# A change to a kernel

A Trainium2 kernel in raw Bass. Each change is traced through the code before it is run; then its result is given, and at the end why.

## The inputs

From the reference program:

~~~python
D_MODEL = 1024
BATCH = 1
SEQ = 1024
DEPTH = 1
DEC_BATCH = 1
DEC_SEQ = 64
PAST_LEN = 512
CHUNK = 64
EPS = 1e-6
BRANCH_W = D_MODEL // 2
GLA_HEADS = 4
GLA_DK = BRANCH_W // 8
GLA_DV = BRANCH_W // GLA_HEADS
GLA_LOWRANK = 16
GLA_TAU = 16.0
GDN_HEADS = 4
GDN_DK = BRANCH_W // GDN_HEADS
GDN_DV = BRANCH_W // GDN_HEADS
CONV_W = 4
S5_WIDTH = BRANCH_W
S5_GROUP = 16
S5_GROUPS = S5_WIDTH // S5_GROUP
S5_STATE = 64
GLA_QK = GLA_HEADS * GLA_DK
GLA_V = GLA_HEADS * GLA_DV
GDN_QK = GDN_HEADS * GDN_DK
GDN_V = GDN_HEADS * GDN_DV
GDN_CONV_CH = 2 * GDN_QK + GDN_V
IN_SIZES = (GLA_QK, GLA_QK, GLA_V, GLA_V, GLA_LOWRANK, GDN_CONV_CH, GDN_HEADS, GDN_HEADS, GDN_V, S5_WIDTH)
D_IN = 2 * GLA_QK + 2 * GLA_V + GLA_LOWRANK + GDN_CONV_CH + 2 * GDN_HEADS + GDN_V + S5_WIDTH
MOE_GROUPS = 4
EXPERTS_PER_GROUP = 4
N_EXPERTS = MOE_GROUPS * EXPERTS_PER_GROUP
TOP_K = 2
D_FF_EXPERT = D_MODEL // 4
kernel_name = 'hybrid_gla_gdn_s5_hmoe_streaming_step'
~~~

The reference program's inputs, by name, type and shape:

~~~text
x_prompt: float32 [1, 1024, 1024]
x_sample: float32 [1, 64, 1024]
c_prompt: float32 [1, 1024]
c_sample: float32 [1, 1024]
state_gla: float32 [1, 1, 4, 64, 128]
state_gdn: float32 [1, 1, 4, 128, 128]
cache_gdn_conv: float32 [1, 1, 3, 1536]
state_s5_re: float32 [1, 1, 32, 64]
state_s5_im: float32 [1, 1, 32, 64]
norm1_w: float32 [1, 1024]
norm2_w: float32 [1, 1024]
final_norm_w: float32 [1024]
w_ada: float32 [1, 1024, 6144]
b_ada: float32 [1, 6144]
w_in: float32 [1, 1024, 4120]
w_alpha_up: float32 [1, 16, 256]
b_alpha: float32 [1, 256]
gla_norm_w: float32 [1, 128]
conv_w: float32 [1, 4, 1536]
gdn_a_log: float32 [1, 4]
gdn_dt_bias: float32 [1, 4]
gdn_norm_w: float32 [1, 128]
s5_a_re: float32 [1, 32, 64]
s5_a_im: float32 [1, 32, 64]
s5_log_dt: float32 [1, 32]
s5_b_re: float32 [1, 32, 64, 16]
s5_b_im: float32 [1, 32, 64, 16]
s5_c_re: float32 [1, 32, 16, 64]
s5_c_im: float32 [1, 32, 16, 64]
s5_d: float32 [1, 512]
w_glu: float32 [1, 512, 512]
b_glu: float32 [1, 512]
w_br_a: float32 [1, 512, 1024]
w_br_b: float32 [1, 512, 1024]
w_br_c: float32 [1, 512, 1024]
w_gate: float32 [1, 1024, 3072]
b_gate: float32 [1, 3072]
w_out: float32 [1, 1024, 1024]
w_route_group: float32 [1, 1024, 4]
b_route_group: float32 [1, 4]
w_route_expert: float32 [1, 1024, 16]
b_route_expert: float32 [1, 16]
w_exp_gate: float32 [1, 16, 1024, 256]
w_exp_up: float32 [1, 16, 1024, 256]
w_exp_down: float32 [1, 16, 256, 1024]
~~~

## The kernel

This version passes the check below. Parts that the changes do not touch are left out, as marked.

~~~python
import math
from contextlib import ExitStack
import numpy as np
import concourse.bass as bass
import concourse.mybir as mybir
F32 = mybir.dt.float32
I32 = mybir.dt.int32
U32 = mybir.dt.uint32
ALU = mybir.AluOpType
ACT = mybir.ActivationFunctionType
AX = mybir.AxisListType
P = 128
D = 1024
KD = D // P
# ... lines 15 to 17 left out
NT = 9
# ... lines 19 to 55 left out
def stage_front(nc, g, d, out):
    with ExitStack() as ctx:
# ... lines 58 to 65 left out
        before = sb("before", [P, 2, PAIRS, NB + 2])
# ... lines 67 to 73 left out
        mix_space = g.mix[:].rearrange("p k t -> p (k t)")
# ... lines 75 to 186 left out
        ps = [ctx.enter_context(nc.psum_tensor(f"fr_ps{b}", [P, 512], F32)) for b in range(8)]
# ... lines 188 to 310 left out
        def _(pe):
# ... lines 312 to 319 left out
            def modulation(k):
                pe.wait_ge(slab_in[k % NSLAB], 16 * (k // NSLAB + 1))
                for c in range(4):
                    row, bank = MOD[c]
                    last = nc.tensor.matmul(ps[6 + bank][row:row + 2, :], c_silu[:, k], slabs[k % NSLAB][:, 512 * c:512 * c + 512],
                                            start=k == 0, stop=k == KD - 1, skip_group_check=True)
# ... lines 326 to 347 left out
            for h in range(2):
                for r in range(2):
                    for t in range(4):
                        last = nc.tensor.matmul(ps[3][ST * h:ST * h + ST, 256 * r + 64 * t:256 * r + 64 * t + 64], c_nat[:, r, t], picks[:, h],
                                                start=r == 0 and t == 0, stop=r == 1 and t == 3, skip_group_check=True)
# ... lines 353 to 384 left out
            for q in range(8):
# ... lines 386 to 388 left out
                for a in range(4):
                    pair, h = 4 * (q // 2) + a, q % 2
                    rows = slice(ST * h, ST * h + ST)
                    for r in range(2):
                        last = nc.tensor.matmul(lag_ps[:, a], b_pow[rows, r, pair, LB - 1, :], g.s5_c_pow[rows, r, pair, 0:LB, :],
                                                start=a == 0 and r == 0, stop=a == 3 and r == 1, skip_group_check=True)
# ... lines 395 to 410 left out
            for p in range(PAIRS):
                if p >= 4:
                    pe.wait_ge(v_done, p - 3)
                for r in range(2):
                    for h in range(2):
                        last = nc.tensor.matmul(ps[4 + p % 4][ST * h:ST * h + ST, NB * r:NB * r + NB],
                                                g.s5_b_cols[:, r, p, ST * h:ST * h + ST], u_cols[:, 2 * p + h],
                                                start=r == 0, stop=r == 1, skip_group_check=True)
                last.then_inc(v_psum, 1)
            def late(k):
                if k >= 0:
                    pe.wait_ge(late_in, 16 * (k + 1))
                for c in range(8):
# ... lines 424 to 428 left out
                    last = nc.tensor.matmul(ps[4 + bank][row:row + 2, :], w, rhs, start=k < 0, stop=k == KD - 1, skip_group_check=True)
# ... lines 430 to 442 left out
            for q, (p0, p1) in enumerate(ROUNDS):
# ... lines 444 to 446 left out
                elif q == 3:
                    pe.wait_ge(late_done, 8)
                elif q:
                    pe.wait_ge(y_done, 2 * (q - 1))
                banks = ps[Y_BANK[q]], ps[Y_BANK[q] + 1]
                for h in range(2):
                    for a, p in enumerate(range(p0, p1)):
                        nc.tensor.matmul(banks[h][:, NB * a:NB * a + NB], g.s5_toeplitz[:, 2 * p + h].rearrange("p l c -> p (l c)"),
                                         u_cols[:, 2 * p + h], start=a == 0, stop=False, skip_group_check=True)
                for a, p in enumerate(range(p0, p1)):
                    for r in range(2):
                        for h in range(2):
                            rows = slice(ST * h, ST * h + ST)
                            last = nc.tensor.matmul(banks[h][:, NB * a:NB * a + NB],
                                                    g.s5_c_pow[rows, r, p, 1:LB + 1, :].rearrange("p l c -> p (l c)"),
                                                    before[rows, r, p, 0:NB], start=False, stop=p == p1 - 1 and r == 1, skip_group_check=True)
# ... lines 463 to 471 left out
        def _(act):
# ... lines 473 to 483 left out
            def unload(i):
                act.wait_ge(x_turned, i + 1)
                nc.scalar.activation(g.h[:, 0:4, P * i:P * i + P], ps[2 * (i % 2)][:].rearrange("p (k t) -> p k t", k=4), ACT.Copy).then_inc(raw_low, 1)
            act.wait_ge(ident_made, 3)
            square(0)
            for i in range(1, NT):
                square(i)
                unload(i - 1)
            unload(NT - 1)
# ... lines 493 to 520 left out
            def gates(j):
                for n, (at, width) in enumerate(PIECES):
                    act.wait_ge(gate_psum, 3 * j + n + 1)
                    nc.scalar.activation(g.mix[:, j, at:at + width], ps[n][:, 0:width], ACT.Sigmoid, bias=b_gate[:, j:j + 1]).then_inc(gate_done, 1)
# ... lines 525 to 550 left out
        def _(dve):
# ... lines 552 to 571 left out
            def unload(i):
                dve.wait_ge(x_turned, i + 1)
                nc.vector.tensor_copy(g.h[:, 4:8, P * i:P * i + P], ps[2 * (i % 2) + 1][:].rearrange("p (k t) -> p k t", k=4)).then_inc(raw_high, 1)
            normalise(0)
            for i in range(1, NT):
                normalise(i)
                unload(i - 1)
            dve.wait_ge(rows_s5_in, 96)
            nc.vector.tensor_copy(rows_s5[32:48].rearrange("p (h s) -> p h s", h=2), step_rows.unsqueeze(2).broadcast_to([PAIRS, 2, ST])).then_inc(step_spread, 1)
            unload(NT - 1)
# ... lines 582 to 741 left out
def stage_glu(nc, g, d):
    with ExitStack() as ctx:
# ... lines 744 to 751 left out
        ps = [ctx.enter_context(nc.psum_tensor(f"glu_ps{b}", [P, 512], F32)) for b in range(8)]
# ... lines 753 to 803 left out
        def _(dve):
# ... lines 805 to 811 left out
            def mix(n):
                l0, l1 = STRIPES[n]
                at, width = piece(n)
                for j in range(KD):
                    q = KD * n + j
                    dve.wait_ge(br_psum, q + 1)
                    to = g.mix[:, j].rearrange("p (b l) -> p l b", l=LB)[:, l0:l1]
# ... lines 819 to 821 left out
            mix(0)
            glu(2)
            mix(1)
            mix(2)
QW = TOK // 4
KH = KD // 2
# ... lines 828 to 831 left out
class Pairs:
# ... lines 833 to 838 left out
    def weights(self, group, name, k):
        if name[0] == "s":
            return self.s[int(name[1]) - 1][:, k]
        return self.raw[group % 2][int(name[2]) - 1][:, KH * (int(name[1]) - 1) + k]
    def moving(self, g, r, name, k):
# ... lines 844 to 846 left out
        return g.h[:, KH * (int(name[1]) - 1) + k, at:at + QW]
# ... lines 848 to 851 left out
def pairs_sums_of_h(nc, dve, g, m):
    def b(half, n):
        return g.h[:, KH * half:KH * half + KH, 0:TOK].rearrange("p k (r n c) -> p n k r c", r=2, n=2)[:, n]
# ... lines 855 to 861 left out
def pairs_sums_of_weights(nc, dve, m, group):
# ... lines 863 to 867 left out
    nc.vector.tensor_tensor(s1, two[:, 0:KH], two[:, KH:], ALU.add).then_inc(m.s_step, 1)
    nc.vector.tensor_tensor(s3, one[:, 0:KH], two[:, 0:KH], ALU.subtract).then_inc(m.s_step, 1)
    dve.wait_ge(m.s_step, 4 * group - 3)
    nc.vector.tensor_tensor(s2, s1, one[:, 0:KH], ALU.subtract).then_inc(m.s_step, 1)
    dve.wait_ge(m.s_step, 4 * group - 1)
    nc.vector.tensor_tensor(s4, one[:, KH:], s2, ALU.subtract).then_inc(m.s_step, 1)
def pairs_tensor(nc, pe, g, m, group, r):
    R = ROUNDS_G * (group - 1) + r
# ... lines 876 to 878 left out
    for name, a, b, start in PRODUCTS:
# ... lines 880 to 889 left out
        for k in range(KH):
            last = nc.tensor.matmul(m.bank[name][:, 0:QW], m.weights(group, a, k), m.moving(g, r, b, k), start=start and k == 0, stop=k == KH - 1,
                                    skip_group_check=True)
# ... lines 893 to 902 left out
def pairs_scalar(nc, act, m, bias, group, r):
    R = ROUNDS_G * (group - 1) + r
# ... lines 905 to 919 left out
def pairs_vector(nc, dve, g, m, group, r):
    R = ROUNDS_G * (group - 1) + r
# ... lines 922 to 941 left out
    for o, (name, tile, quarter) in enumerate(OUTPUTS):
        at, j = 2 * QW * r + QW * quarter, 2 * group + tile
        now, mix = m.out(R, name), g.mix[:, j, at:at + QW]
# ... lines 945 to 948 left out
        nc.vector.tensor_tensor(mix, mix, now, ALU.add).then_inc(m.add, 1)
def stage_gla(nc, g, d, out):
    with ExitStack() as ctx:
# ... lines 952 to 994 left out
        ps = [ctx.enter_context(nc.psum_tensor(f"gla_ps{b}", [P, 512], F32)) for b in range(8)]
# ... lines 996 to 1003 left out
        m = Pairs(sem, gate_ps + (ps[2],), br_ps + (ps[3],),
# ... lines 1005 to 1008 left out
                  t=[space[:, KD * QW * q:KD * QW * (q + 1)].rearrange("p (k r c) -> p k r c", k=KH, r=2) for q in range(4)],
                  s=[sums_w[:, KH * P * q:KH * P * (q + 1)].rearrange("p (k c) -> p k c", k=KH) for q in range(4)],
# ... lines 1011 to 1172 left out
        def _(dve):
# ... lines 1174 to 1228 left out
            for j in range(2):
                for n, (at, width) in enumerate(PIECES):
# ... lines 1231 to 1233 left out
                    mix, gate = g.mix[:, j, at:at + width], merge_gate[n][:, 0:width]
                    nc.vector.tensor_tensor(gate, gate, br_ps[n][:, 0:width], ALU.mult).then_inc(merge_added, 1)
                    dve.wait_ge(merge_added, q + 1)
                    nc.vector.tensor_tensor(mix, mix, gate, ALU.add).then_inc(merge_done, 1)
# ... lines 1238 to 1242 left out
        def _(pe):
            def product(q):
# ... lines 1245 to 1250 left out
                for k in range(KD):
                    if kind == "a":
                        at, width = PIECES[n]
                        rows = slice(32 * (k % 4), 32 * (k % 4) + 32)
                        last = nc.tensor.matmul(ps[q % 4][rows, 0:width], w_aa[:, k], g.h[:, k, at:at + width], start=k < 4, stop=k >= KD - 4,
                                                skip_group_check=True)
# ... lines 1257 to 1281 left out
            def attention(i):
# ... lines 1283 to 1291 left out
                for half in range(2):
                    rows = slice(GDK * half, GDK * half + GDK)
                    for a in range(2):
                        last = nc.tensor.matmul(ps[2 + half][:, P * a:P * a + P], k_all[rows, a, tile], q_all[rows, a, tile],
                                                start=a == 0, stop=a == 1, skip_group_check=True)
                    last.then_inc(att_psum, 1)
            attention(0)
            for i in range(NT):
                b = i % 2
                pe.wait_ge(k_rows_done, i + 1)
                for c in chunks_of(i):
# ... lines 1303 to 1305 left out
                    for a in range(2):
                        for half in range(2):
                            h = 2 * a + half
                            last = nc.tensor.matmul(ps[4 + c][GDK * half:GDK * half + GDK, DV * a:DV * a + DV],
                                                    k_rows[tok, b, GDK * h:GDK * h + GDK], g.gla_v[tok, i, DV * h:DV * h + DV],
                                                    start=a == 0, stop=a == 1, skip_group_check=True)
# ... lines 1312 to 1315 left out
                for h in range(HEADS):
                    a, half = h // 2, h % 2
                    nc.tensor.matmul(o_bank(i, half)[:, DV * a:DV * a + DV], att[:, b, h], g.gla_v[:, i, DV * h:DV * h + DV],
                                     start=a == 0, stop=False, skip_group_check=True)
                for c in chunks_of(i):
# ... lines 1321 to 1323 left out
                    for h in range(HEADS):
                        a, half = h // 2, h % 2
                        rows = slice(GDK * half, GDK * half + GDK)
                        last = nc.tensor.matmul(o_bank(i, half)[CHUNK * c:CHUNK * c + CHUNK, DV * a:DV * a + DV],
                                                q_all[rows, a, P * i + CHUNK * c:P * i + CHUNK * c + CHUNK], state_mid[rows, c, a],
                                                start=False, stop=True, skip_group_check=True)
# ... lines 1330 to 1370 left out
def stage_gdn_in(nc, g, d, out):
    with ExitStack() as ctx:
# ... lines 1373 to 1406 left out
        ps = [ctx.enter_context(nc.psum_tensor(f"cv_ps{b}", [P, 512], F32)) for b in range(8)]
# ... lines 1408 to 1414 left out
        m = Pairs(sem, ps[0:2] + [ps[2], ps[3]], (),
                  raw=[[g.cv_w(b) for b in range(2)], [g.gdn_qk[:, 6 + b, 0:KD * P].rearrange("p (k c) -> p k c", k=KD) for b in range(2)]],
                  w_br=(), t=[x[:, KD * QW * q:KD * QW * (q + 1)].rearrange("p (k r c) -> p k r c", k=KH, r=2) for x in (branch_space, v_space) for q in range(2)],
                  s=[v_cols[:, q // 2, KH * P * (q % 2):KH * P * (q % 2 + 1)].rearrange("p (k c) -> p k c", k=KH) for q in range(4)],
                  p1=g.gdn_spare[:], v=g.gdn_spare[:], sets=())
        def plain(j):
            return j if j < 2 else j - len(PAIRED)
# ... lines 1422 to 1430 left out
        def raw_complete(queue, j):
# ... lines 1432 to 1434 left out
            else:
                queue.wait_ge(raw_done, 4 * (plain(j) + 1))
        @block.sync
        def _(sp):
# ... lines 1439 to 1452 left out
            for j in range(V0, NCV):
                if j < V0 + 2:
                    sp.wait_ge(m.prod, 28)
                else:
                    sp.wait_ge(psum, 3 * plain(j - 1))
# ... lines 1458 to 1463 left out
        def _(pool):
# ... lines 1465 to 1476 left out
            def mask(m):
# ... lines 1478 to 1480 left out
                elif m <= 4:
# ... lines 1482 to 1487 left out
                elif m <= 7:
# ... lines 1489 to 1491 left out
                elif m == 8:
                    nc.gpsimd.memset(g.gdn_state[:], 0.0)
                elif m == 9:
# ... lines 1495 to 1509 left out
        def _(pe):
# ... lines 1511 to 1522 left out
            def lengths(heads):
# ... lines 1524 to 1526 left out
                for n, (at, width) in enumerate(PIECES):
                    for a, j in enumerate(heads):
                        last = nc.tensor.matmul(narrow_ps[n][32 * a:32 * a + 32, 0:width], pick[:, j], squares[:, j % 3, at:at + width],
                                                start=j < 3, stop=False, skip_group_check=True)
                last.then_inc(sq_psum, 1)
            def rates():
                pe.wait_ge(ba_loaded, 16)
                for n, (at, width) in enumerate(PIECES):
                    for k in range(KD):
                        a = k % 3
                        last = nc.tensor.matmul(narrow_ps[n][32 * a:32 * a + 32, 0:width], w_ba[:, k], g.h[:, k, at:at + width],
                                                start=False, stop=k >= KD - 3, skip_group_check=True)
                    last.then_inc(narrow_psum, 1)
            def turn_narrow():
                pe.wait_ge(narrow_out, 3)
                pe.wait_ge(folds, 2)
                for i in range(NT):
                    last = nc.tensor.matmul(narrow_ps[1][:, NARROW * i:NARROW * i + NARROW], narrow_cols[:, P * i:P * i + P], fold[:],
                                            start=i == 0, stop=i == NT - 1, skip_group_check=True)
                last.then_inc(narrow_turned, 1)
            def product(j):
                pe.wait_ge(w_loaded[j % 2], 16 * (plain(j) // 2 + 1))
                for n, (at, width) in enumerate(PIECES):
                    if j == V0:
                        pe.wait_ge(*((low_done, 6), (m.sums, 26), (m.sums, 29))[n])
                    elif j:
                        pe.wait_ge(raw_done, 4 * (plain(j) - 1) + n + (2 if n == 2 else 1))
# ... lines 1554 to 1560 left out
            def pair_products(group, r):
                R = 2 * (group - 1) + r
# ... lines 1563 to 1566 left out
                for name, a, b, start in PRODUCTS:
                    if r == 0 and a[0] == "s":
                        m.s_ready(pe, group, a)
                    if start:
                        if R:
                            pe.wait_ge(*dict(x=(low_done, R), z2=(m.sums, 5 * R), y=(m.sums, 5 * R - 4), z1=(m.sums, 5 * R - 1))[name])
                        elif name != "z2":
# ... lines 1574 to 1576 left out
                    for k in range(KH):
                        last = nc.tensor.matmul(m.bank[name][:, 0:QW], m.weights(group, a, k), m.moving(g, r, b, k), start=start and k == 0, stop=k == KH - 1,
                                                skip_group_check=True)
# ... lines 1580 to 1599 left out
        def _(act):
# ... lines 1601 to 1616 left out
            def copy_piece(j, n):
                at, width = PIECES[n]
                act.wait_ge(psum, 3 * plain(j) + n + 1)
# ... lines 1620 to 1688 left out
        def _(dve):
# ... lines 1690 to 1785 left out
            dve.wait_ge(raw_done, 4 * plain(last) + 2)
# ... lines 1787 to 1794 left out
def stage_gdn(nc, g, d, out):
    with ExitStack() as ctx:
# ... lines 1797 to 1834 left out
        ps = [ctx.enter_context(nc.psum_tensor(f"gd_ps{b}", [P, HEADS, P], F32)) for b in range(8)]
# ... lines 1836 to 2060 left out
        def _(pe):
            def product(bank, lhs, rhs, done):
                for h in range(HEADS):
                    last = nc.tensor.matmul(ps[bank][:, h], lhs(h), rhs(h), start=h == 0, stop=h == HEADS - 1,
                                            skip_group_check=True)
                last.then_inc(S[done], 1)
            def corners(to, lhs, rhs, done, start=True, cs=(0, 1)):
                for h in range(HEADS):
                    for c in cs:
                        last = nc.tensor.matmul(to[rows(c), h], lhs(h, c), rhs(h, c), start=start and h == 0, stop=h == HEADS - 1,
                                                skip_group_check=True)
# ... lines 2072 to 2078 left out
            def gate(i, q):
# ... lines 2080 to 2086 left out
                for k in range(*SHARES[share]):
                    last = nc.tensor.matmul(gate_ps[:, 0:width], w_gate[:, c % 2, k], g.h[:, k, at:at + width], start=k == 0, stop=k == KD - 1,
                                            skip_group_check=True)
# ... lines 2090 to 2092 left out
            for q, m in enumerate((g.upto[:], g.after[:], g.row_sel[:, 0:P], g.row_sel[:, P:2 * P])):
                last = nc.tensor.matmul(ps[0][:].rearrange("p h t -> p (h t)")[:, NG_ * q:NG_ * q + NG_], m, flat_g,
                                        start=q == 0, stop=False, skip_group_check=True)
            for c in range(2):
                last = nc.tensor.matmul(ps[0][:].rearrange("p h t -> p (h t)")[rows(1 - c), NG_ * 4:NG_ * 5], g.upto[:, rows(c)], flat_g,
                                        start=False, stop=True, skip_group_check=True)
            last.then_inc(S["pre_psum"], 1)
            def decay(i):
# ... lines 2101 to 2106 left out
                for c in range(2):
                    last = nc.tensor.matmul(pair(3)[rows(c), 1].rearrange("p h t -> p (h t)"), masks[rows(c), 0],
                                            steps[rows(c)].rearrange("p h t -> p (h t)"), start=False, stop=True, skip_group_check=True)
# ... lines 2110 to 2129 left out
            def solve(i, c):
# ... lines 2131 to 2147 left out
                for h in range(HEADS):
                    nc.tensor.matmul(ps[5][rows(1 - c), h], q_all[:, h, chunk(i, c)], s[:, h], start=h == 0, stop=h == HEADS - 1, skip_group_check=True)
                    last = nc.tensor.matmul(ps[4][rows(c), h], wk[b][:, h, rows(c)], s[:, h], start=False, stop=h == HEADS - 1, skip_group_check=True)
# ... lines 2151 to 2172 left out
            for i in range(NT):
# ... lines 2174 to 2219 left out
                for h in range(HEADS):
                    for c, bank in enumerate((2, 0)):
                        last = nc.tensor.matmul(pair(bank)[:, 0, h], k_in[i % 2][rows(c), h], solve_t[i % 2][rows(c), h], start=h == 0,
                                                stop=h == HEADS - 1, skip_group_check=True)
# ... lines 2224 to 2228 left out
def stage_out_merge(nc, g, d):
    with ExitStack() as ctx:
# ... lines 2231 to 2234 left out
        sums_space = sb("sums", [P, 4 * KH * P + KD * QW])
# ... lines 2236 to 2249 left out
        ps = [ctx.enter_context(nc.psum_tensor(f"go_ps{b}", [P, 512], F32)) for b in range(8)]
# ... lines 2251 to 2254 left out
        t_spaces = [sums_space[:, 4 * KH * P:], g.rows_space[:, 0:KD * QW], g.rows_space[:, KD * QW:2 * KD * QW], g.rows_space[:, 2 * KD * QW:3 * KD * QW]]
        m = Pairs(sem, gate_ps + [ps[6]], br_ps + [ps[7]],
# ... lines 2257 to 2259 left out
                  t=[t[:, 0:KD * QW].rearrange("p (k r c) -> p k r c", k=KH, r=2) for t in t_spaces],
                  s=[sums_space[:, KH * P * q:KH * P * (q + 1)].rearrange("p (k c) -> p k c", k=KH) for q in range(4)],
# ... lines 2262 to 2380 left out
        def _(dve):
# ... lines 2382 to 2403 left out
            for j in range(2):
                for n, (at, width) in enumerate(PIECES):
                    q = 3 * j + n
                    dve.wait_ge(mix_gate_done, q + 1)
                    dve.wait_ge(br_psum, q + 1)
                    mix, now = g.mix[:, j, at:at + width], mix_gate[n][:, 0:width]
                    nc.vector.tensor_tensor(now, now, br_ps[n][:, 0:width], ALU.mult).then_inc(added, 1)
                    dve.wait_ge(added, q + 1)
                    nc.vector.tensor_tensor(mix, mix, now, ALU.add).then_inc(mixed, 1)
            dve.wait_ge(turned, NT)
            for group in range(1, KD // 2):
                for r in range(2):
                    pairs_vector(nc, dve, g, m, group, r)
LANES = 2
SUB = P // LANES
SUBS = 50
SLOTS = SUBS // LANES
RING = 4
XS = SLOTS * P
LIST = 32
NL = NG + NE
def gather_slot(nc, g, s):
    nc.gpsimd.indirect_dma_start(g.x_rows[:, s % 2], None, g.h2_dram,
                                 bass.IndirectOffsetOnAxis(ap=g.row_token[:, s:s + 1], axis=0)).then_inc(g.x_loaded[s % 2], 16)
def tiles_of(t):
    return t[:].rearrange("p k t -> p (k t)").rearrange("p (i c) -> p i c", i=NT)
def stage_project(nc, g, d):
    with ExitStack() as ctx:
        def sb(name, shape):
            return ctx.enter_context(nc.sbuf_tensor("pj_" + name, shape, F32))
        def sem(name):
            return (g.kept if name in SOFTWARE_DMA else ctx).enter_context(nc.semaphore("pj_" + name))
        w, rows, norm_row, w_route, b_route = g.w_out, g.mod_rows, g.norm_row, g.w_route, g.b_route
        token_i = ctx.enter_context(nc.sbuf_tensor("pj_token_i", [P, NT], I32))
        place_i = ctx.enter_context(nc.sbuf_tensor("pj_place_i", [P, P], I32))
        h2 = sb("h2", [P, 3, D])
        h2t = sb("h2t", [P, 2, KD, P])
        branch_sum = sb("branch_sum", [P, 2, D])
        t_sums = sb("t_sums", [P, 4, KH, 512])
        p1 = sb("p1", [P, 512])
        ssq = sb("ssq", [P, NT])
        std = sb("std", [P, NT])
        rstd = sb("rstd", [P, NT])
        logits = sb("logits", [P, 2, P])
        S = {n: sem(n) for n in ("pads scale added ssq std rstd scaled h2 stored0 stored1 stored2 "
                                 "proj_psum gated turned h2t logit_psum logit_out logit_turned made set_up picked "
                         "prod p1_done sums t_step s_step").split()}
        S.update(w_loaded=g.w_out_loaded, rows_loaded=g.rows_loaded, route_loaded=g.route_loaded)
        x_loaded = [sem(f"x_tile{i}") for i in range(NT)]
        stored = [S["stored0"], S["stored1"], S["stored2"]]
        ps = [ctx.enter_context(nc.psum_tensor(f"pj_ps{b}", [P, 512], F32)) for b in range(8)]
        block = ctx.enter_context(nc.Block())
        x1 = tiles_of(g.h)
        bank = {n: ps[b] for b, n in enumerate(("x", "y", "z1", "z2"))}
        s_sums = [g.mix[:, KH * (q % 2):KH * (q % 2) + KH, P * (q // 2):P * (q // 2) + P] for q in range(4)]
        S_ORDER, T_ORDER = ("s1", "s3", "s2", "s4"), ("t3", "t1", "t2", "t4")
        PLAIN, PAIR_TILES = (0, 1, NT - 1), ((2, 3), (4, 5), (6, 7))
        AHEAD = 3
        def tokens_of(i, half):
            return g.mix[:, KH * (half - 1):KH * half, P * i:P * i + P]
        @block.sync
        def _(sp):
            for i in range(NT - 1):
                sp.dma_start(x1[:, i, :], d["x_prompt"][0, P * i:P * i + P, :]).then_inc(x_loaded[i], 16)
            sp.dma_start(x1[0:DEC, NT - 1, :], d["x_sample"][0]).then_inc(x_loaded[NT - 1], 16)
            for i in range(NT):
                n = P if i < NT - 1 else DEC
                sp.wait_ge(S["h2"], i + 1)
                sp.dma_start(g.h2_dram[P * i:P * i + n, :], h2[0:n, i % 3]).then_inc(stored[i % 3], 16)
            for s in stored:
                sp.wait_ge(s, 48)
        @block.gpsimd
        def _(pool):
            nc.gpsimd.memset(g.not_before, 0.0).then_inc(S["made"], 1)
            pool.wait_ge(S["made"], 1)
            nc.gpsimd.affine_select(out=g.not_before, in_=g.not_before, compare_op=ALU.is_gt, fill=-1.0, base=0,
                                    pattern=[[1, P]], channel_multiplier=-1).then_inc(S["made"], 1)
            pool.wait_ge(S["made"], 2)
            nc.gpsimd.iota(token_i[:], pattern=[[P, NT]], base=0, channel_multiplier=1).then_inc(S["made"], 1)
            pool.wait_ge(S["made"], 3)
# ... lines 2484 to 2497 stand in the diff
                    return s_sums[int(name[1]) - 1][:, k]
                return tokens_of(PAIR_TILES[pair][int(name[2]) - 1], int(name[1]))[:, k]
            def moving(name, k):
                if name[0] == "t":
                    return t_sums[:, int(name[1]) - 1, k]
                return w[:, KH * (int(name[1]) - 1) + k, 512 * (int(name[2]) - 1):512 * int(name[2])]
            def products(pair, part):
                for name, a, b, start in PRODUCTS[part]:
                    if a[0] == "s":
                        pe.wait_ge(S["s_step"], 4 * pair + S_ORDER.index(a) + 1)
                    if b[0] == "t":
                        pe.wait_ge(S["t_step"], T_ORDER.index(b) + 1)
                    if start:
                        if pair == 0:
                            pe.wait_ge(S["gated"], {"x": 1, "y": 2, "z1": 3, "z2": 4}[name])
                        elif name == "x":
                            pe.wait_ge(S["gated"], 4 * pair + 2)
                        else:
                            pe.wait_ge(S["sums"], 5 * pair)
                    elif name == "x":
                        pe.wait_ge(S["p1_done"], pair + 1)
                    else:
                        pe.wait_ge(S["sums"], 5 * pair + (2 if name == "z1" else 3))
                    for k in range(KH):
                        last = nc.tensor.matmul(bank[name][:], stationary(pair, a, k), moving(b, k), start=start and k == 0, stop=k == KH - 1,
                                                skip_group_check=True)
# ... lines 2524 to 2530 stand in the diff
                if i == 0:
                    pe.wait_ge(S["picked"], 1)
                return nc.tensor.matmul(ps[7][:, NL * i:NL * i + NL], logits[:, i % 2], g.pick[:, 0:NL], start=i == 0, stop=i == NT - 1, skip_group_check=True)
            pe.wait_ge(S["w_loaded"], 32)
            for i in range(AHEAD):
                project(i)
            pe.wait_ge(S["route_loaded"], 64)
            for i in range(NT):
                pe.wait_ge(S["h2"], i + 1)
                if i:
                    pe.wait_ge(S["h2t"], 2 * i)
                for k in range(KD):
                    last = nc.tensor.transpose(ps[4 + k // 4][:, P * (k % 4):P * (k % 4) + P], h2[:, i % 3, P * k:P * k + P], g.ident[:])
# ... lines 2544 to 2549 stand in the diff
                for k in range(KD):
                    at = LIST * (k % 4)
                    last = nc.tensor.matmul(ps[6][at:at + LIST, 0:P], w_route[:, k], h2t[:, i % 2, k], start=k < 4, stop=k >= KD - 4,
                                            skip_group_check=True)
                last.then_inc(S["logit_psum"], 1)
                if i:
                    turn_logits(i - 1)
            pe.wait_ge(S["logit_out"], NT)
            turn_logits(NT - 1).then_inc(S["logit_turned"], 1)
        @block.vector
        def _(dve):
            def sums_of_tokens(pair):
                one, two = ([tokens_of(i, half) for half in (1, 2)] for i in PAIR_TILES[pair])
                s1, s2, s3, s4 = s_sums
                if pair == 0:
                    dve.wait_ge(S["proj_psum"], 4)
                else:
                    dve.wait_ge(S["prod"], 7 * pair - 1)
                nc.vector.tensor_tensor(s1, two[0], two[1], ALU.add).then_inc(S["s_step"], 1)
                nc.vector.tensor_tensor(s3, one[0], two[0], ALU.subtract).then_inc(S["s_step"], 1)
                dve.wait_ge(S["s_step"], 4 * pair + 1)
                nc.vector.tensor_tensor(s2, s1, one[0], ALU.subtract).then_inc(S["s_step"], 1)
                dve.wait_ge(S["s_step"], 4 * pair + 3)
                nc.vector.tensor_tensor(s4, one[1], s2, ALU.subtract).then_inc(S["s_step"], 1)
            def sums_of_weights():
                def b(half, n):
                    return w[:, KH * (half - 1):KH * half, 512 * (n - 1):512 * n]
                t1, t2, t3, t4 = (t_sums[:, q] for q in range(4))
                dve.wait_ge(S["w_loaded"], 32)
                nc.vector.tensor_tensor(t3, b(2, 2), b(1, 2), ALU.subtract).then_inc(S["t_step"], 1)
                nc.vector.tensor_tensor(t1, b(1, 2), b(1, 1), ALU.subtract).then_inc(S["t_step"], 1)
                dve.wait_ge(S["t_step"], 2)
                nc.vector.tensor_tensor(t2, b(2, 2), t1, ALU.subtract).then_inc(S["t_step"], 1)
                dve.wait_ge(S["t_step"], 3)
                nc.vector.tensor_tensor(t4, b(2, 1), t2, ALU.subtract).then_inc(S["t_step"], 1)
            def add_pair(pair):
                first, base, done = 4 + 4 * pair, 5 * pair, 7 * pair
                gate_row = [rows[:, 0, 0, 512 * c:512 * c + 512] for c in range(2)]
                to = [[branch_sum[:, t, 512 * c:512 * c + 512] for c in range(2)] for t in range(2)]
                dve.wait_ge(S["added"], 2 + 2 * pair)
                dve.wait_ge(S["p1_done"], pair + 1)
                dve.wait_ge(S["prod"], done + 3)
                nc.vector.tensor_tensor(p1[:], p1[:], bank["y"][:], ALU.add).then_inc(S["sums"], 1)
                dve.wait_ge(S["sums"], base + 1)
                dve.wait_ge(S["prod"], done + 4)
                nc.vector.tensor_tensor(to[1][1], p1[:], bank["z1"][:], ALU.add).then_inc(S["sums"], 1)
                dve.wait_ge(S["sums"], base + 2)
                nc.vector.tensor_tensor(to[1][1], to[1][1], bank["z2"][:], ALU.add).then_inc(S["sums"], 1)
                dve.wait_ge(S["sums"], base + 3)
                nc.vector.tensor_tensor(to[1][1], to[1][1], gate_row[1], ALU.mult)
                if pair:
                    logit(2 * pair - 1)
                dve.wait_ge(S["prod"], done + 5)
                nc.vector.tensor_tensor(to[0][0], bank["x"][:], gate_row[0], ALU.mult).then_inc(S["gated"], 2)
                dve.wait_ge(S["prod"], done + 6)
                nc.vector.tensor_tensor(to[0][1], p1[:], bank["z1"][:], ALU.add).then_inc(S["sums"], 1)
                dve.wait_ge(S["sums"], base + 4)
                nc.vector.tensor_tensor(to[0][1], to[0][1], gate_row[1], ALU.mult).then_inc(S["gated"], 1)
                dve.wait_ge(S["gated"], first + 3)
                add_x(2 * pair + 2)
                dve.wait_ge(S["prod"], done + 7)
                nc.vector.tensor_tensor(to[1][0], p1[:], bank["z2"][:], ALU.add).then_inc(S["sums"], 1)
                dve.wait_ge(S["sums"], base + 5)
                nc.vector.tensor_tensor(to[1][0], to[1][0], gate_row[0], ALU.mult).then_inc(S["gated"], 1)
                if pair + 1 < len(PAIR_TILES):
                    sums_of_tokens(pair + 1)
                dve.wait_ge(S["gated"], first + 4)
                add_x(2 * pair + 3)
            nc.vector.memset(x1[64:128, 8, :], 0.0).then_inc(S["pads"], 1)
            nc.vector.tensor_tensor_scan(g.count, g.ones[:, 0:NE], g.ones[:, 0:NE], 0.0, ALU.mult, ALU.add).then_inc(S["set_up"], 1)
            nc.vector.memset(g.reset, 1.0).then_inc(S["set_up"], 1)
            nc.vector.tensor_tensor(g.pick, g.ident[:, 0:LIST], g.ident[:, LIST:2 * LIST], ALU.add).then_inc(S["set_up"], 1)
            dve.wait_ge(S["set_up"], 3)
            nc.vector.tensor_scalar(g.rank, g.count, -1.0, NE + 1.0, ALU.mult, ALU.add)
            nc.vector.memset(g.reset.rearrange("p (e i) -> p e i", e=NE)[:, :, 0:1], 0.0)
            nc.vector.tensor_tensor(g.pick, g.pick, g.ident[:, 2 * LIST:3 * LIST], ALU.add).then_inc(S["set_up"], 1)
            dve.wait_ge(S["set_up"], 4)
            nc.vector.tensor_tensor(g.pick, g.pick, g.ident[:, 3 * LIST:4 * LIST], ALU.add).then_inc(S["picked"], 1)
            dve.wait_ge(S["made"], 4)
            nc.vector.tensor_copy(g.token, token_i[:])
            nc.vector.tensor_copy(g.place, place_i[:])
            dve.wait_ge(S["rows_loaded"], 112)
            for who in range(2):
                nc.vector.scalar_tensor_tensor(rows[:, 1, who], rows[:, 1, who], 1.0, norm_row[:], ALU.add, ALU.mult).then_inc(S["scale"], 1)
            dve.wait_ge(S["pads"], 1)
            sums_of_weights()
            def logit(i):
                dve.wait_ge(S["logit_psum"], i + 1)
                nc.vector.tensor_scalar(logits[:, i % 2], ps[6][:, 0:P], b_route[:, 0:1], None, ALU.add).then_inc(S["logit_out"], 1)
            dve.wait_ge(S["route_loaded"], 64)
            def add_x(i):
                n = P if i < NT - 1 else DEC
                dve.wait_ge(x_loaded[i], 16)
                nc.vector.tensor_tensor(x1[0:n, i], x1[0:n, i], branch_sum[0:n, i % 2], ALU.add).then_inc(S["added"], 1)
            def add_branches(i):
                n, who = (P, 0) if i < NT - 1 else (DEC, 1)
                for c in range(2):
# ... lines 2647 to 2652 stand in the diff
                who = 0 if i < NT - 1 else 1
                dve.wait_ge(S["std"], i + 1)
                nc.vector.reciprocal(rstd[:, i:i + 1], std[:, i:i + 1]).then_inc(S["rstd"], 1)
                dve.wait_ge(S["rstd"], i + 1)
                dve.wait_ge(S["scale"], 2)
                if i >= 3:
                    dve.wait_ge(stored[i % 3], 16 * (i // 3))
                    dve.wait_ge(S["turned"], i - 2)
                nc.vector.scalar_tensor_tensor(h2[:, i % 3], x1[:, i], rstd[:, i:i + 1], rows[:, 1, who], ALU.mult, ALU.mult).then_inc(S["scaled"], 1)
                dve.wait_ge(S["scaled"], i + 1)
                nc.vector.tensor_tensor(h2[:, i % 3], h2[:, i % 3], rows[:, 2, who], ALU.add).then_inc(S["h2"], 1)
            add_branches(0)
            normalise(0)
            sums_of_tokens(0)
            add_branches(1)
            normalise(1)
            for pair, (one, two) in enumerate(PAIR_TILES):
                add_pair(pair)
                logit(2 * pair)
# ... lines 2672 to 2680 stand in the diff
        @block.scalar
        def _(act):
            def unload(i):
                for c in range(2):
                    act.wait_ge(S["turned"], i + 1)
                    if i >= 2:
                        act.wait_ge(S["logit_psum"], i - 1)
                    nc.scalar.activation(h2t[:, i % 2, 4 * c:4 * c + 4], ps[4 + c][:].rearrange("p (k t) -> p k t", k=4), ACT.Copy).then_inc(S["h2t"], 1)
            def square(i):
                act.wait_ge(S["added"], i + 1)
                if i >= 3:
                    act.wait_ge(stored[i % 3], 16 * (i // 3))
                    act.wait_ge(S["turned"], i - 2)
                nc.scalar.activation(h2[:, i % 3], x1[:, i], ACT.Square, accum_out=ssq[:, i:i + 1]).then_inc(S["ssq"], 1)
                act.wait_ge(S["ssq"], i + 1)
                nc.scalar.activation(std[:, i:i + 1], ssq[:, i:i + 1], ACT.Sqrt, scale=1.0 / D, bias=g.eps[:]).then_inc(S["std"], 1)
            square(0)
            square(1)
            for pair, (one, two) in enumerate(PAIR_TILES):
                act.wait_ge(S["prod"], 7 * pair + 1)
                if pair:
                    act.wait_ge(S["sums"], 5 * pair)
                nc.scalar.activation(p1[:], bank["x"][:], ACT.Copy).then_inc(S["p1_done"], 1)
                unload(one - 2)
# ... lines 2705 to 2712 stand in the diff
    with ExitStack() as ctx:
        def sb(name, shape, dt=F32):
            return ctx.enter_context(nc.sbuf_tensor("ex_" + name, shape, dt))
        def sem(name):
            return (g.kept if name in SOFTWARE_DMA else ctx).enter_context(nc.semaphore("ex_" + name))
        lane_in = sb("lane_in", [P, 2, KD, 2 * FF])
        lane_down = sb("lane_down", [P, FF // P, D])
        x = g.x_rows
        xt = sb("xt", [P, 2, KD, P])
        silu = sb("silu", [P, FF])
        inner = sb("inner", [P, FF])
        inner_t = sb("inner_t", [P, FF // P, P])
        y = sb("y", [P, D])
        before, place, token, rank, reset, pick = g.not_before, g.place, g.token, g.rank, g.reset, g.pick
        scratch = g.ring[:, RING - 1]
        used = 0
        def part(shape, dt=F32):
            nonlocal used
            n = math.prod(shape)
            flat, used = scratch[:, used:used + n], used + n
            flat = flat if dt == F32 else flat.bitcast(dt)
            if len(shape) == 1:
                return flat
            axes = " ".join("abc"[:len(shape)])
            return flat.rearrange(f"p ({axes}) -> p {axes}", **dict(zip("abc", shape)))
        at_i = part([2, 2, NT], I32)
        at = part([2, 2, NT])
        row_hot = part([2, NT, P])
        tile_hot = part([2, NT, LIST])
        tile_w = part([2, NT, LIST])
        listing = part([P])[0:3 * LIST]
        listing_w = part([P])[0:3 * LIST]
        choice_no = part([2, NT])
        trash = part([1])
        listed = part([SLOTS])
        listed_i = part([SLOTS], U32)
        spare = part([SLOTS])
        g_max = part([NT])
        g_exp = part([NT, NG])
        p_group = part([NT])
        g_hot = part([NT, NG])
        inside = part([NT, NE])
        cand = part([NT, NE])
        best = part([NT])
        top = part([2, NT])
        hot = part([2, NT, NE])
        both = part([NT, NE])
        ratio = part([NT])
        slot = part([NT, NE])
        upto = part([NE, NT])
        tiles = part([2, NE])
        tiles_i = part([2, NE], I32)
        owner_i = part([SUBS], I32)[0:1]
        ends = part([NE])
        slot_f = part([2, NT])
        passed = part([NE])
        owner_col = part([1])
        owner = part([SUBS])[0:1]
        last = part([2, SLOTS])[0:1]
        S = {n: sem(n) for n in ("step number exp_done psum owned owners owners_known hot summed listing_out listed rows_known homes_known rows_late "
                                 "free_known weights_hot weights_summed weights_out weights_listed rows_weighed stored low_turned high_turned xt_out in_copied_act in_copied_dve down_copied gu_psum silu inner inner_turned inner_t "
                                 "down_psum y_out gain_diff y_gain final_loaded half_added rows_summed part_added ssq std rstd out_ready out_stored").split()}
        rows_in = [sem(f"rows_in{i}") for i in range(NT)]
        x1 = tiles_of(g.h)
        rows = [g.ring[:, i // 3, 2 * D * (i % 3):2 * D * (i % 3) + 2 * D].rearrange("p (k c) -> p k c", k=2) for i in range(NT)]
        square, final_w = xt[:, 0].rearrange("p k t -> p (k t)"), x[:, 1]
        def size(i):
            return P if i < NT - 1 else DEC
        x_loaded = g.x_loaded
        ssq, std, rstd = (g.row_sel[:, a:a + NT] for a in (64, 80, 96))
        ps = [ctx.enter_context(nc.psum_tensor(f"ex_ps{b}", [P, 512], F32)) for b in range(7)]
        low_ps, high_ps, gu_ps, down_ps, inner_ps = ps[0], ps[1], ps[2:4], ps[4:6], ps[6]
        sum_ps = [ps[0:2], ps[2:4]]
        block = ctx.enter_context(nc.Block())
        A, B = slice(0, SUB), slice(SUB, P)
        ACT_K = 2
        ADDED = [1]
        for i in range(1, NT):
            ADDED.append(ADDED[-1] + 2)
# ... lines 2792 to 2847 left out
        def _(pe):
# ... lines 2849 to 2854 left out
            def sum_list(to, tiles):
                for q in range(2 * NT):
# ... lines 2857 to 2860 left out
                    last = nc.tensor.matmul(to[at:at + LIST, 0:P], tiles[0:n, k, i], row_hot[0:n, k, i], start=q < 3, stop=q >= 2 * NT - 3,
                                            skip_group_check=True)
# ... lines 2863 to 2881 left out
            def gate_up(s, place):
# ... lines 2883 to 2887 left out
                for k in range(KD):
                    nc.tensor.matmul(gu_ps[s % 2][A], xt[:, s % 2, k, A], ring_part(place, 2 * FF * k, 2 * FF), start=k == 0, stop=k == KD - 1,
                                     skip_group_check=True)
                    last = nc.tensor.matmul(gu_ps[s % 2][B], xt[:, s % 2, k, B], lane_in[:, s % 2, k], start=k == 0, stop=k == KD - 1,
                                            skip_group_check=True)
# ... lines 2893 to 2900 left out
            def down(s, place):
# ... lines 2902 to 2905 left out
                for c in range(2):
                    for k in range(FF // P):
                        nc.tensor.matmul(down_ps[c][A], inner_t[:, k, A], ring_part(place, 2 * KD * FF + D * k + 512 * c, 512), start=k == 0,
                                         stop=k == FF // P - 1, skip_group_check=True)
                        last = nc.tensor.matmul(down_ps[c][B], inner_t[:, k, B], lane_down[:, k, 512 * c:512 * c + 512], start=k == 0,
                                                stop=k == FF // P - 1, skip_group_check=True)
# ... lines 2912 to 2936 left out
        def _(act):
# ... lines 2938 to 2941 left out
            def unload(s):
                act.wait_ge(S["low_turned"], s + 1)
                if s >= 2:
                    act.wait_ge(S["gu_psum"], s - 1)
                nc.scalar.activation(xt[:, s % 2, 0:4], low_ps[:].rearrange("p (k t) -> p k t", k=4), ACT.Copy).then_inc(S["xt_out"], 1)
# ... lines 2947 to 2967 left out
            unload(0)
            copy_in(1, after)
            copy_down(0, now)
            for s in range(SLOTS):
# ... lines 2972 to 2978 left out
                if s + 1 < SLOTS:
                    unload(s + 1)
# ... lines 2981 to 2992 left out
        def _(dve):
# ... lines 2994 to 3088 left out
            def unload(s):
                dve.wait_ge(S["high_turned"], s + 1)
                if s >= 2:
                    dve.wait_ge(S["gu_psum"], s - 1)
                nc.vector.tensor_copy(xt[:, s % 2, 4:8], high_ps[:].rearrange("p (k t) -> p k t", k=4)).then_inc(S["xt_out"], 1)
# ... lines 3094 to 3138 left out
            unload(0)
# ... lines 3140 to 3144 left out
            unload(1)
            for s in range(SLOTS):
# ... lines 3147 to 3149 left out
                if s + 2 < SLOTS:
                    copy_in(s + 2, later)
                    unload(s + 2)
# ... lines 3153 to 3182 left out
def build(nc, d, out):
    g = Shared()
    out = dict(y=out[0:2], gla=(out[2], out[7]), gdn=(out[3], out[8]), conv=(out[4], out[9]), s5=(out[5:7], out[10:12]))
    with ExitStack() as ctx:
# ... lines 3187 to 3202 left out
        g.after = sb("after", [P, P])
# ... lines 3204 to 3212 left out
        g.mix = sb("mix", [P, KD, TOK], mixes)
# ... lines 3214 to 3314 left out
~~~

## The check

Each version is built for the chip and then run in the instruction-level simulator with its race detector on. The run must end, and the outputs must be finite and agree with the reference within bounds. A version can fail by a data race, a semaphore race, a deadlock, NaN or inf, wrong values, a read of memory that it has not written, or a refusal by the build. The simulator fills memory that was never written with NaN and refuses most reads of bytes that still belong to an earlier tile.

## Change 1, to the kernel above

~~~diff
--- before.py
+++ after.py
@@ -2484,14 +2484,14 @@
             nc.gpsimd.iota(place_i[:], pattern=[[1, P]], base=0, channel_multiplier=0).then_inc(S["made"], 1)
         @block.tensor
         def _(pe):
-            def plain(i):
+            def plain(i, c, ks=range(KD)):
                 n = P if i < NT - 1 else DEC
                 if i == NT - 1:
                     pe.wait_ge(S["gated"], 2 * (NT - 1) - 2)
-                for c in range(2):
-                    for k in range(KD):
-                        last = nc.tensor.matmul(ps[2 * (i % 2) + c][0:n], g.mix[:, k, P * i:P * i + n], w[:, k, 512 * c:512 * c + 512],
-                                                start=k == 0, stop=k == KD - 1)
+                for k in ks:
+                    last = nc.tensor.matmul(ps[2 * (i % 2) + c][0:n], g.mix[:, k, P * i:P * i + n], w[:, k, 512 * c:512 * c + 512],
+                                            start=k == 0, stop=k == KD - 1, skip_group_check=True)
+                if ks[-1] == KD - 1:
                     last.then_inc(S["proj_psum"], 1)
             def stationary(pair, name, k):
                 if name[0] == "s":
@@ -2524,7 +2524,9 @@
                     last.then_inc(S["prod"], 1)
             def project(i):
                 if i in PLAIN:
-                    plain(i)
+                    plain(i, 0)
+                    if i < NT - 1:
+                        plain(i, 1)
                 else:
                     products(i // 2 - 1, slice(0, 4) if i % 2 == 0 else slice(4, 7))
             def turn_logits(i):
@@ -2544,6 +2546,9 @@
                 last.then_inc(S["turned"], 1)
                 if i + AHEAD < NT:
                     project(i + AHEAD)
+                elif i < NT - 1:
+                    half = KH * (i - (NT - AHEAD))
+                    plain(NT - 1, 1, range(half, half + KH))
                 pe.wait_ge(S["h2t"], 2 * i + 2)
                 if i:
                     pe.wait_ge(S["logit_out"], i)
@@ -2647,6 +2652,9 @@
                     half = slice(512 * c, 512 * c + 512)
                     dve.wait_ge(S["proj_psum"], 2 * PLAIN.index(i) + c + 1)
                     nc.vector.tensor_tensor(branch_sum[0:n, i % 2, half], ps[2 * (i % 2) + c][0:n], rows[0:n, 0, who, half], ALU.mult).then_inc(S["gated"], 1)
+                    if i == NT - 1 and c == 0:
+                        logit(NT - 4)
+                        logit(NT - 3)
                 dve.wait_ge(S["gated"], 2 * i + 2)
                 add_x(i)
             def normalise(i):
@@ -2672,9 +2680,8 @@
                 normalise(one)
                 normalise(two)
             add_branches(NT - 1)
-            logit(NT - 4)
             normalise(NT - 1)
-            for i in range(NT - 3, NT):
+            for i in range(NT - 2, NT):
                 logit(i)
             dve.wait_ge(S["logit_turned"], 1)
             nc.vector.tensor_copy(g.logits[:].rearrange("p i e -> p (i e)"), ps[7][:, 0:NT * NL])
@@ -2705,8 +2712,9 @@
                 square(one)
                 unload(two - 2)
                 square(two)
+            unload(NT - 3)
             square(NT - 1)
-            for i in range(NT - 3, NT):
+            for i in range(NT - 2, NT):
                 unload(i)
 LOGIT_STEP, BOTH_STEP, RATIO_STEP, SLOT_STEP = 2, 21, 22, 44
 def stage_experts(nc, g, d, out):
~~~

### Trace

1. Hunks in order.
 - `plain(i, c, ks=range(KD))`: one column half per call over a chosen k range. It touches `ps[2*(i%2)+c]`, `proj_psum` and the `gated` wait; `skip_group_check=True` is new.
 - `project`: tiles 0 and 1 get both halves, tile 8 only c=0.
 - PE loop: a new `elif i < NT - 1` runs `plain(8, 1, ...)` in two k ranges.
 - `add_branches`: for i=8 after c=0 it calls `logit(5)` and `logit(6)`, touching `ps[6]`, `logits` and `logit_out`.
 - DVE tail: `logit(5)` goes, and the last loop becomes `range(7, 9)`.
 - ACT tail: `unload(6)` moves ahead of `square(8)`, and the loop becomes 7, 8.

2. Does each k run exactly once for tile 8, half 1? NT=9, AHEAD=3, KH=4. For i=0..5, `i + AHEAD < NT` holds, so project(3)..project(8) run. At i=6, half = 4*(6-6) = 0, range(0,4). At i=7, half = 4, range(4,8). At i=8 neither branch runs. All eight k are used, with start at k=0 in trip 6 and stop at k=7 in trip 7.

3. `proj_psum` count. `ks[-1] == KD - 1` is true for full ranges and for range(4,8), and false for range(0,4), whose last element is 3. plain(0,0), (0,1), (1,0), (1,1) give 1..4, plain(8,0) gives 5, and the second part of plain(8,1) gives 6. DVE waits `2 * PLAIN.index(i) + c + 1`: 1, 2, 3, 4, then 5 and 6 for tile 8. `sums_of_tokens(0)` still waits 4. The counts agree.

4. Is `ps[1]` free when trip 6 starts it? Tile 8 uses ps[0] and ps[1], which are banks x and y. The wait is `gated >= 14`. Gated totals: 4 from tiles 0 and 1, 8 after pair 0, 12 after pair 1, and 14 when pair 2's `to[0][0]` product, which reads bank x, completes with +2. Bank y was read earlier in `add_pair(2)` by the p1 addition, and DVE waited on `sums >= base + 1` before continuing. So 14 proves both reads are done. ACT's copy of bank x precedes that through `p1_done`. The products that wrote y precede on PE, whose matmuls complete in program order.

5. Can the group in ps[1], open across two trips, be damaged? Between its halves PE writes ps[6] (logits 6), ps[7] (turn_logits(5)) and ps[4], ps[5] (transposes of tile 7). The Trainium skill's PSUM page says `first_mm` clears bits only over the bank holding its output, in the quadrants written. ps[1] is a full 2 KiB tensor of its own, and nothing else starts there after k=0. k=4..7 therefore add onto set bits. The group check is switched off for these matmuls by the new argument.

6. Does DVE read an accumulating bank? For c=0 it waits 5 and reads ps[0] rows 0:64 while PE may be writing ps[1], another bank. For c=1 it waits 6, raised by the k=7 matmul. No PE write to ps[1] follows.

7. Are the stationary and moving operands intact in trips 6 and 7? `g.mix[:, k, 1024:1088]` is read. `s_sums` writes into `g.mix` at columns `P * (q // 2)`, which is 0..255, tiles 0 and 1 only. `w` is only read by `sums_of_weights` and PE here; the printed SP and Pool code writes neither buffer.

8. Trip 5 of PE: transposes of tile 5, then plain(8,0) waiting 14. Pair 2's products were issued at trips 3 and 4. `logit(3)` in `add_pair(2)` needs logit_psum 4, from trip 3. Trip 4's `logit_out >= 4` is met by that logit(3). DVE reaches 14 without anything from trip 5. Trip 5 then needs h2t 12, from ACT `unload(5)`, which follows turned 6; and logit_out 5 from `logit(4)` after `add_pair(2)`. logit_psum becomes 6.

9. Trip 6: h2 >= 7 comes from normalise(6), after square(6). h2t >= 12 already stands. turned becomes 7, and the half matmuls of plain(8,1) pass 14. Then h2t >= 14 needs `unload(6)`. ACT now runs it right after square(7), before square(8); its waits are turned 7 and logit_psum 5, both met. Then `logit_out >= 6` needs logit(5): DVE is in `add_branches(8)`, after proj_psum 5 (trip 5), with logit_psum 6 met. logit_psum reaches 7.

10. Trip 7, the suspected cycle: half 1 of tile 8 feeds `added` 9, which gates square(8), which ACT runs before unload(7). PE asks h2 >= 8, raised by normalise(7), ahead of `add_branches(8)` on DVE; h2t >= 14 is met. It transposes tile 7, then issues k=4..7, raising proj_psum 6, before it asks for h2t >= 16. DVE meanwhile does logit(6) on logit_psum 7 (trip 6), then c=1 on 6, gated 18, add_x(8), added 9. square(8) runs, then unload(7) gives h2t 16. `logit_out >= 7` is already met by logit(6). The cycle is broken because the matmuls precede the h2t wait.

11. Trip 8: h2 >= 9 from normalise(8), std 9, square(8). h2t 16 stands. turned 9, unload(8) gives 18. `logit_out >= 8` is logit(7), after normalise(8), on logit_psum 8 from trip 7. After the loop, logit_out 9 needs logit(8) on logit_psum 9. logit_turned follows. Logits run 0..8 once each: 0..4 as before, 5 and 6 inside, 7 and 8 last.

12. Double buffers for the moved calls. logit(6) writes `logits[:, 0]`, last read by turn_logits(4) in trip 5; logit_psum 7 comes from a later PE matmul. logit(5) writes slot 1, read by turn_logits(3) in trip 4, before logit_psum 6. PE overwrites ps[6] in trip 7 only after logit_out 7. unload(6) writes `h2t[:, 0]` after logit_psum 5, when tile 4's matmuls are done. PE rewrites ps[4] and ps[5] in trip 7 after h2t 14.

13. Other neighbours. `branch_sum[0:64, 0]` was last read by add_x(6); normalise(6) waited for std 7, which follows added 7, so the overwrite is ordered. add_x(8) waits `gated >= 18` = 16 + 2, covering both halves. square(8) overwrites h2 slot 2 under stored 32 and turned 6, both unchanged. `logit` is defined in the same function scope before its call.

14. Weighing: no fault was found. The riskiest new access is the split accumulation in ps[1] across trips 6 and 7 with its completion feeding square(8). It is closed by `pe.wait_ge(S["gated"], 14)` in value, by the increment only at `ks[-1] == KD - 1`, and by unload(6) and logit(6) being moved ahead. The forecast is that the version passes.

Verdict before the run: it passes the check (chance of passing: 95 in 100).

### Result

The version passed the check.

## Why change 1 passed

A near version deadlocked:

~~~text
DeadlockException: Deadlock detected!
simulate(): machine quiescent with 6 timeline(s) still parked — deadlock:
  Core 0: DVE waits for PE, PE waits for ACT, ACT waits for DVE.
  Core 0: DVE is stuck at I-10445 (TensorTensor, kernel.py:2654): pj_proj_psum (Sem158) is 5 and must be >= 6. PE I-10188 (Matmult, kernel.py:2492) would add 1, but comes 22 instructions after I-10164, where PE is stuck.
  Core 0: PE is stuck at I-10164 (EventSemaphore, just before kernel.py:2557): pj_h2t (Sem161) is 12 and must be >= 14. ACT I-10560 (Activation, kernel.py:2693) would add 1, but comes 4 instructions after I-10554, where ACT is stuck; 5 more instructions would add to it.
[cut]
~~~

From that version to this one:

~~~diff
--- before.py
+++ after.py
@@ -2653,4 +2653,7 @@
                     dve.wait_ge(S["proj_psum"], 2 * PLAIN.index(i) + c + 1)
                     nc.vector.tensor_tensor(branch_sum[0:n, i % 2, half], ps[2 * (i % 2) + c][0:n], rows[0:n, 0, who, half], ALU.mult).then_inc(S["gated"], 1)
+                    if i == NT - 1 and c == 0:
+                        logit(NT - 4)
+                        logit(NT - 3)
                 dve.wait_ge(S["gated"], 2 * i + 2)
                 add_x(i)
@@ -2678,7 +2681,6 @@
                 normalise(two)
             add_branches(NT - 1)
-            logit(NT - 4)
             normalise(NT - 1)
-            for i in range(NT - 3, NT):
+            for i in range(NT - 2, NT):
                 logit(i)
             dve.wait_ge(S["logit_turned"], 1)
@@ -2711,6 +2713,7 @@
                 unload(two - 2)
                 square(two)
+            unload(NT - 3)
             square(NT - 1)
-            for i in range(NT - 3, NT):
+            for i in range(NT - 2, NT):
                 unload(i)
 LOGIT_STEP, BOTH_STEP, RATIO_STEP, SLOT_STEP = 2, 21, 22, 44
~~~

The easy place to break is the tail of tile 8. Half 1 is split: `range(0,4)` in PE trip 6 and `range(4,8)` in trip 7, so `proj_psum` reaches 6 only in trip 7. Everything PE awaits in trip 6 must therefore come without that 6.

Trip 6 waits for `h2t` 14, which only `unload(6)` supplies. In the near version it stood after `square(NT - 1)`, which waits for `added` 9. That needs `gated` 18, hence `proj_psum` 6. The message shows this ring: DVE holds at `pj_proj_psum` 5 of 6, PE at `pj_h2t` 12 of 14, and ACT waits for DVE. DVE is already past `normalise(7)`, so ACT has finished `square(7)`, and its only wait on DVE before `unload(6)` is `added` 9 in `square(8)`. The line `unload(NT - 3)` before `square(NT - 1)` cuts it.

A second ring would remain. Trip 6 also waits for `logit_out` 6, and the old `logit(NT - 4)` followed the whole of `add_branches(NT - 1)`. Moving it after c=0, which needs only `proj_psum` 5 from trip 5, cuts that ring. A version with only the ACT move was not run.

The deciding rule comes from the code: waits on one queue hold back everything after them. In trip 7 the matmuls stand before the `h2t` 16 wait, so `unload(7)` may stay behind `square(8)`.

On a chip. No chip run of this version is shown, and a pass in the simulator leaves that open.

The trace in hindsight. Steps 9 and 10 decided it: trip 6 gets `h2t` 14 and `logit_out` 6 before half 1 finishes, and trip 7 raises `proj_psum` to 6 before asking for `h2t` 16.

Step 14 is false in "unload(6) and logit(6) being moved ahead": the needed logit is `logit(5)`, which gives trip 6 its `logit_out` 6. `logit(6)` serves only trip 7's wait for 7, which comes after `proj_psum` 6, so it could have stayed after `add_branches(NT - 1)`. Step 9 had named `logit(5)` correctly.

The other counts hold on recount: `gated` 14 and 18, `added` 9, `proj_psum` 5 and 6. The pass settles the split sum in `ps[1]` in the simulator. Some steps rested on left-out lines: steps 6, 7 and 13 take `DEC` as 64 and steps 4 and 8 take `PRODUCTS` as seven entries. The definitions are not printed, but `memset(x1[64:128, 8, :], 0.0)` and the waits on `7 * pair` agree with them.

To carry over. When part of a product is pushed into later trips of a loop, list each wait in the trips before its last part, and check that the ACT and DVE instructions that meet them do not stand behind a wait on the finished product.
